# A change to a kernel

A Trainium2 kernel in raw Bass. Each change is traced through the code before it is run; then its result is given, and at the end why.

## The inputs

From the reference program:

~~~python
D_MODEL = 1024
BATCH = 1
SEQ = 256
DEPTH = 2
HEAD_DIM = 64
MLA_HEADS = 8
MLA_Q_RANK = 256
MLA_KV_RANK = 128
MLA_NOPE = 64
MLA_ROPE = 32
MLA_V = 64
DSA_HEADS = 4
IDX_HEADS = 8
IDX_DIM = 32
DSA_TOPK_MAX = 256
DIL_CONFIGS = ((128, 1), (512, 4), (2048, 16))
DIL_HEADS = 4
MIX_WIDTH = (MLA_HEADS + DSA_HEADS + DIL_HEADS) * HEAD_DIM
ROPE_THETA = 500000.0
ROT_HEAD_DIMS = HEAD_DIM // 4
ROT_IDX_DIMS = IDX_DIM // 4
Q_BLOCK = 128
N_GROUPS = 4
EXPERTS_PER_GROUP = 8
TOP_K_IN_GROUP = 2
EXPERT_HIDDEN = 256
DEEPNORM_ALPHA = (2.0 * DEPTH) ** 0.25
DEEPNORM_BETA = (8.0 * DEPTH) ** -0.25
LN_EPS = 1e-5
RMS_EPS = 1e-6
NEG_INF = -1e30
IN_SPLITS = (MLA_Q_RANK, MLA_KV_RANK, MLA_ROPE,
             DSA_HEADS * HEAD_DIM, HEAD_DIM, HEAD_DIM,
             IDX_HEADS * IDX_DIM, IDX_DIM, IDX_HEADS,
             3 * len(DIL_CONFIGS) * DIL_HEADS * HEAD_DIM)
IN_COLS = sum(IN_SPLITS)
GRID_W = 64
CTX_LEN = 256
N_MIXERS = 3
D_FF = 4 * D_MODEL
GLA_HEADS = 4
def setup_inputs(seed=0):
    out = dict(first_inputs(seed))
    for name, value in second_inputs(seed + 1).items():
        if name != "x":
            out[name + "_2"] = value
    return out
def setup_inputs(seed=0):
    import zlib
    import numpy as np
    out = dict(_drawn_inputs(seed))
    spreads = {}
    factors = {'mla_q_norm': 8.0,
     'mla_kv_norm': 8.0,
     'router_group_b': 8.0,
     'router_expert_b': 7.84,
     'gla_b_a2_2': 5.053,
     'gla_norm_2': 23.309,
     'ssd_conv_b_2': 8.0,
     'ssd_d_2': 8.0,
     'ssd_norm_2': 27.277}
    for name, (base, spread) in spreads.items():
        noise = np.random.default_rng([zlib.crc32(name.encode()), seed]).standard_normal(out[name].shape)
        drawn = base * np.exp(spread * noise) if base else spread * noise
        out[name] = __import__('jax').numpy.asarray(drawn.astype(out[name].dtype))
    for name, factor in factors.items():
        out[name] = (out[name] * factor).astype(out[name].dtype)
    return out
~~~

## The kernel

This version passes the check below. Parts that the changes do not touch are left out, as marked.

~~~python
import math
from contextlib import ExitStack
import numpy as np
import concourse.bass as bass
from concourse import mybir
F32 = mybir.dt.float32
F32R = mybir.dt.float32r
I32 = mybir.dt.int32
ALU = mybir.AluOpType
ACT = mybir.ActivationFunctionType
AX = mybir.AxisListType.X
P = 128
D = 1024
KT = D // P
SEQ = 256
# ... lines 16 to 27 left out
CHUNK = 512
# ... lines 29 to 32 left out
QUADS, MQ, PAIR = 12, 8, 256
PAIRS = QUADS // 2
STEPS_E = [(0, None), (1, 8), (2, None), (3, 9), (4, None), (5, 10), (6, 11), (7, None)]
TURN_OF = {q: n for n, q in enumerate(q for step in STEPS_E for q in step if q is not None)}
GATHER_IN = {0: 4, 1: 1, 3: 2, 4: 5, 5: 3}
GATHERS = [0] + list(GATHER_IN.values())
MC_IOTA, MC_LT, MC_ONE, MC_E32, MC_OVR, MC_THR, MC_J, MC_PAIR, MC_PQ = 0, 256, 384, 512, 544, 576, 584, 600, 606
# ... lines 40 to 81 left out
class Ring:
# ... lines 83 to 89 left out
    def bank(self, key):
        return self.at[key][0]
    def claim(self, eng, key, l=0, step=0):
        b, i = self.at[key]
        eng.wait_ge(self.empty[b], l * self.uses[b] + (i + 1) + step)
    def filled(self, eng, key, l=0, step=0):
        b, i = self.at[key]
        eng.wait_ge(self.full[b], l * self.uses[b] + (i + 2) + step)
    def read(self, eng, key, l=0, step=0):
# ... lines 99 to 102 left out
    def read_done(self, ins, key):
        ins.then_inc(self.empty[self.at[key][0]], 1)
def plan_block1(full, empty):
# ... lines 106 to 129 left out
    for n, k in enumerate(keys):
# ... lines 131 to 137 left out
    for a, o in STEPS_E:
        r.plan(("gu", a), 4)
        if o is not None:
# ... lines 141 to 145 left out
        if o is not None:
            r.plan(("hT", o), 7)
        for n in range(2):
            r.plan(("d", a, n), (6 if o is None else 4) + n)
        if o is not None:
# ... lines 151 to 156 left out
def block1(nc, io, c, XA, W, WLO, next_landed, dram_ada):
    X = XA[:, 0:TT, :]
    with ExitStack() as ctx:
        place = [ctx]
        def sb(name, shape, dt=F32):
            return place[0].enter_context(nc.sbuf_tensor(name, shape, dt))
        def sem(name):
            return ctx.enter_context(nc.semaphore(name))
        ident, tab = c["ident"], c["tab"]
        bank = c["banks"]
# ... lines 167 to 175 left out
        M8 = sb("M8", [P, 8])
        DW = sb("DW", [P, 3, TT, 3, 4])
        RT = sb("RT", [P, 6, TT, NROUT])
        BN = sb("BN", [P, TT, 2, 6])
        MV = sb("MV", [P, TT, 2])
# ... lines 181 to 186 stand in the diff
        with ExitStack() as low:
            XTH = low.enter_context(nc.sbuf_tensor("XTH", [P, KT, SEQ], F32R))
            XTL = low.enter_context(nc.sbuf_tensor("XTL", [P, KT, SEQ], F32R))
        QT = sb("QT", [P, 2, 4, SEQ])
# ... lines 191 to 193 left out
        with ExitStack() as low:
            WDH0 = low.enter_context(nc.sbuf_tensor("WDH0", [P, KT, CHUNK], F32R))
# ... lines 196 to 205 left out
        with ExitStack() as low:
            WDH = [WDH0, low.enter_context(nc.sbuf_tensor("WDH1", [P, KT, CHUNK], F32R))]
        CQT = sb("CQT", [P, 3, SEQ])
        O = sb("O", [P, TT, D])
# ... lines 210 to 216 left out
        WC = sb("WC", [P, 4, 2, D])
# ... lines 218 to 226 left out
        SELG = sb("SELG", [P, TT, PAIR], F32R)
        DG = sb("DG", [P, 2, 2, TT, P])
        ranked = DG[:].rearrange("p a s t n -> p (a s t n)")[:, 0:5 * NEXP].rearrange("p (b e) -> p b e", e=NEXP)
        MS, MS2 = ranked[:, 0:2], ranked[:, 2:5]
# ... lines 231 to 238 stand in the diff
        empty = [sem(f"a_empty{b}") for b in range(8)]
        r = plan_block1(full, empty)
        w_in = [sem(f"a_dense_landed{s}") for s in range(2)]
# ... lines 242 to 264 left out
        hot_rdy = sem("a_hot_experts")
        slot_rdy, wsel_rdy = sem("a_slots"), sem("a_pair_weights")
        diag_rdy = sem("a_diagonals")
        ids_rdy = sem("a_overflow_ids")
# ... lines 269 to 274 stand in the diff
        arow = sem("a_ada_rows")
        ctx_in = sem("a_context_rows")
        vec_in, cond_rdy = sem("a_condition_vectors"), sem("a_condition_ready")
        arow_st, acol_in = sem("a_ada_rows_stored"), sem("a_ada_columns")
# ... lines 279 to 288 left out
        block = ctx.enter_context(nc.Block())
# ... lines 290 to 295 left out
        def chunk_src(l, n, half):
            if n < N_IN:
                c0, c1 = n * CHUNK, min(IN_COLS, (n + 1) * CHUNK)
# ... lines 299 to 307 left out
            n0 = (n - MIX0) * CHUNK
            src = io["w_o"].rearrange("l (k p) n -> l p k n", p=P)[bass.ds(l, 1), :, 4 * half:4 * half + 4, n0:n0 + CHUNK]
            return one(src), WD[:, n % 2, 4 * half:4 * half + 4, :]
        def width(n):
            return min(CHUNK, IN_COLS - n * CHUNK)
# ... lines 313 to 315 left out
        def _(sp):
            for s in full + empty + used + [combined]:
                sp.sem_inc(s, 1)
            sp.sem_inc(start, 1)
            with sp.Fori(0, DEPTH, 1) as l:
                for n in range(MIX0):
                    if n >= 2:
                        r.filled(sp, last_use[n - 2], l)
                    else:
                        sp.wait_ge(used[0], l * QUADS + 1)
# ... lines 326 to 330 left out
                for u in range(12):
                    for half in range(2):
                        r.filled(sp, free[2 * u + half] if u < 3 else ("ada", u - 3), l)
                        sp.dma_start(ada_half(u, half), one(ada_src[bass.ds(l, 1), :, 4 * half:4 * half + 4, u * CHUNK:(u + 1) * CHUNK])
# ... lines 335 to 341 left out
                def load(q, k):
                    sp.wait_ge(used[k], l * QUADS + (TURN_OF[q] + 1))
                    if q == 0:
                        sp.nop(nofuse=True)
# ... lines 346 to 352 left out
                sp.nop(nofuse=True)
                load(0, 0)
                for q in range(1, MQ):
                    for k in range(3):
                        load(q, k)
            sp.wait_ge(used[0], DEPTH * QUADS + 1)
            for n, key in enumerate(list(after)[0:SLOTS]):
                for half in range(2):
                    sp.dma_start(W[:, n, 4 * half:4 * half + 4, 0:after[key].width],
                                 after[key].src[:, 4 * half:4 * half + 4, :]).then_inc(next_landed[n], 16)
        @block.gpsimd
        def _(pool):
            pool.wait_ge(start, 1)
            pool.dma_start(c["vecs"][:, :, 0], io["c_2"][0].rearrange("(k p) -> p k", p=P), allow_slow_non_contiguous=True).then_inc(vec_in, 16)
            pool.dma_start(c["vecs"][:, :, 1], io["c_ctx_2"].rearrange("(k p) -> p k", p=P), allow_slow_non_contiguous=True).then_inc(vec_in, 16)
            pool.wait_ge(abias_zero, 1)
            pool.wait_ge(w_in[1], 32)
            pool.dma_start(MASK[:], io["masks"]).then_inc(mask_in, 16)
            pool.dma_start(RC[:], io["route"]).then_inc(mask_in, 16)
            pool.dma_start(XA[:, 2:4, :], io["ctx_2"][0].rearrange("(t p) n -> p t n", p=P)).then_inc(ctx_in, 16)
            with pool.Fori(0, DEPTH, 1) as l:
                lay = bass.ds(l, 1)
                pool.wait_ge(w_in[1], l * 16 * NCH + 32)
                pool.nop(nofuse=True)
                pool.wait_ge(x_ready, 2 * TT * l + TT)
                pool.nop(nofuse=True)
                for j in range(4):
                    pool.dma_start(ABIAS[32 * j:32 * j + 2],
                                   io["ada_b_2"].rearrange("l (n j x) -> l j n x", j=4, x=P)[lay, j].partition_broadcast(2).rearrange("p o n x -> p (o n) x")
                                   ).then_inc(abias_in, 16)
                pool.dma_start(GN[:, 0:QR].unsqueeze(1), io["mla_q_norm"][lay, :].partition_broadcast(P)).then_inc(consts_in, 16)
                pool.dma_start(GN[:, QR:QR + KVR].unsqueeze(1), io["mla_kv_norm"][lay, :].partition_broadcast(P)).then_inc(consts_in, 16)
# ... lines 385 to 392 left out
                for n, name in enumerate(("ln1_g", "ln1_b")):
                    pool.dma_start(LN[:, n, :].unsqueeze(1), io[name][lay, :].partition_broadcast(P)).then_inc(ln_in, 16)
                pool.wait_ge(arow, l + 1)
                pool.nop(nofuse=True)
# ... lines 397 to 400 left out
                pool.nop(nofuse=True)
# ... lines 402 to 408 left out
                for t in range(TT):
                    pool.wait_ge(xh_done, TT * l + t + 1)
                    pool.nop(nofuse=True)
                    last = nc.gpsimd.tensor_tensor(XL[:, t], X[:, t, :].rearrange("p (n k) -> p k n", k=KT), XH[:, t].bitcast(F32),
                                                   ALU.subtract)
                last.then_inc(xl_done, 1)
                pool.wait_ge(x_ready, 2 * TT * l + 2 * TT)
                pool.nop(nofuse=True)
                for n, name in enumerate(("ln2_g", "ln2_b")):
# ... lines 418 to 420 left out
        def _(pe):
            pe.wait_ge(start, 1)
            def turn(l, key, blocks, step=P):
                r.claim(pe, key, l)
                pe.nop(nofuse=True)
                for j, src in enumerate(blocks):
# ... lines 427 to 513 left out
            def project(l, n, t):
# ... lines 515 to 520 left out
                for k in range(KT):
                    if t == 0 and k % 2 == 0:
                        pe.wait_ge(u_lo, l * PER + 4 * (n - 1) + k // 2 + 1)
                        pe.nop(nofuse=True)
                    hi, lo = WDH[n % 2][:, k, 0:w], WDL[:, n % 2, k, 0:w]
                    for z, (x, a) in enumerate(((XTH, hi), (XTL, hi), (XTH, lo))):
# ... lines 527 to 532 left out
            def ranks(l):
# ... lines 534 to 536 left out
                pe.nop(nofuse=True)
                keep_busy(key, 4)
                pe.wait_ge(hot_rdy, l + 1)
                pe.nop(nofuse=True)
                before, ones = RC[:, MC_LT:MC_LT + P], RC[:, MC_ONE:MC_ONE + P]
# ... lines 542 to 544 left out
            def gather(l, j):
                if j == 0:
                    r.claim(pe, ("ga", 0, 0), l)
                    pe.nop(nofuse=True)
                    keep_busy(("ga", 0, 0), 4)
                pe.wait_ge(selg_rdy, l * PAIRS + (GATHERS.index(j) + 1))
                for half in range(4):
                    key = ("ga", j, half)
                    r.claim(pe, key, l)
                    for k in (2 * half, 2 * half + 1):
                        for t in range(TT):
                            for part, x in enumerate((XH, XL)):
# ... lines 557 to 560 left out
            def weights_landed(l, k, i):
                per = 64 if k == 2 else 128
                done = [q for q in TURN_OF if TURN_OF[q] <= TURN_OF[i]]
                pe.wait_ge(landed[k], l * (32 * MQ + per * (QUADS - MQ)) + sum(32 if q < MQ else per for q in done))
            def gate_up(l, a, o, between):
                quads = (a,) if o is None else (a, o)
# ... lines 567 to 569 left out
                for q in quads:
                    key = ("gu", q)
                    xg = XG[0 if q < MQ else 1]
                    for part in range(2):
# ... lines 574 to 581 left out
                        if part == 0:
                            last.then_inc(used[0], 1)
                            if between is not None and q == a:
# ... lines 585 to 588 left out
            def rows(l):
                for n in range(2):
# ... lines 591 to 593 left out
                    for s in range(2):
                        for t in range(TT):
                            c0 = (2 * s + t) * P
                            last = nc.tensor.matmul(bank[r.bank(key)][:, c0:c0 + P], RC[:, MC_ONE:MC_ONE + P],
                                                    DG[:, n, s, t, :], start=True, stop=True)
                    r.fill_done(last, key)
            def turn_hidden(l, i):
                r.read(pe, ("gu", i), l)
                turn(l, ("hT", i), [H[i // MQ][:, f, :] for f in range(2)])
            def down(l, i):
                r.read(pe, ("hT", i), l)
                weights_landed(l, 2, i)
                for n in range(2):
                    key = ("d", i, n)
                    r.claim(pe, key, l)
                    for f in range(2):
                        for g in range(4):
                            last = nc.tensor.matmul(bank[r.bank(key)][32 * g:32 * g + 32, :],
                                                    H[i // MQ][:, f, 32 * g:32 * g + 32],
                                                    WC[:, g, f, n * CHUNK:(n + 1) * CHUNK], start=(f == 0), stop=(f == 1))
                    r.fill_done(last, key)
                pe.drain().then_inc(used[2], 1)
            def combine(l, i):
                pe.wait_ge(swt_rdy, l * QUADS + (TURN_OF[i] + 1))
                for n in range(2):
                    r.read(pe, ("d", i, n), l)
                for t in range(TT):
                    for n in range(2):
# ... lines 622 to 629 stand in the diff
                    last.then_inc(combined, 1)
                else:
                    pe.drain().then_inc(combined, 1)
            with pe.Fori(0, DEPTH, 1) as l:
                for n in range(N_IN):
                    w = min(CHUNK, IN_COLS - n * CHUNK)
# ... lines 636 to 702 left out
                for n in range(2):
                    m = MIX0 + n
                    pe.wait_ge(w_in[m % 2], l * 16 * NCH + 32 * (m // 2) + 32)
                    for t in range(TT):
                        dense(l, ("mix", n, t), [XT[:, k, t * P:(t + 1) * P] for k in range(KT)],
                              [WD[:, m % 2, k, :] for k in range(KT)], CHUNK)
# ... lines 709 to 722 left out
                for a, o in STEPS_E:
# ... lines 724 to 727 left out
                    if o is not None:
# ... lines 729 to 739 left out
        def _(act):
            act.wait_ge(start, 1)
            def copy(l, key, dst, src, func=ACT.Copy):
                r.filled(act, key, l)
                r.read_done(nc.scalar.activation(dst, src, func), key)
# ... lines 745 to 775 left out
            with act.Fori(0, DEPTH, 1) as l:
# ... lines 777 to 780 left out
                for h in range(2):
                    nc.scalar.activation(XTH[:, 4 * h:4 * h + 4, :], XT[:, 4 * h:4 * h + 4, :], ACT.Copy).then_inc(xt_hi, 1)
                def high_weights(n):
                    act.wait_ge(w_in[n % 2], l * 16 * NCH + 32 * (n // 2) + 32)
                    act.nop(nofuse=True)
                    for q in range(4):
                        nc.scalar.activation(WDH[n % 2][:, 2 * q:2 * q + 2, 0:width(n)], WD[:, n % 2, 2 * q:2 * q + 2, 0:width(n)],
                                             ACT.Copy).then_inc(u_hi, 1)
# ... lines 789 to 802 left out
                for t in range(TT):
                    key = ("cT", t)
                    copy(l, key, CQT[:, :, t * P:(t + 1) * P], bank[r.bank(key)][:, 0:384].rearrange("p (k n) -> p k n", k=3))
                for n in range(2):
                    for t in range(TT):
                        key = ("q", n, t)
                        copy(l, key, QM[:, t, n * 384:(n + 1) * 384], bank[r.bank(key)][:, 0:384])
                for n in range(2):
                    for t in range(TT):
# ... lines 812 to 814 left out
                        nc.scalar.activation(KM[:, t, 4 * n:4 * n + 4, 0:NOPE], b[:, :, 0:NOPE], ACT.Copy)
                        r.read_done(nc.scalar.activation(
                            VM[:, t, 256 * n:256 * n + 256].rearrange("p (h d) -> p h d", h=4), b[:, :, NOPE:], ACT.Copy), key)
                for t in range(TT):
                    for h in range(2):
                        key = ("qiT", t, h)
                        copy(l, key, QIT[0:IDX_D, 4 * h:4 * h + 4, t * P:(t + 1) * P],
                             bank[r.bank(key)][0:IDX_D, :].rearrange("p (h n) -> p h n", h=4))
                copy(l, ("kiT",), KIT[:], bank[r.bank(("kiT",))][0:IDX_D, 0:SEQ])
                for t in range(TT):
                    n = (t + 1) * P
                    per = 4 if t == 0 else 2
                    for j in range(IDX_H // per):
                        key = ("rel", t, j)
                        copy(l, key, (REL0, REL)[t][:, j * per:(j + 1) * per, 0:n],
                             bank[r.bank(key)][:, 0:per * n].rearrange("p (h n) -> p h n", h=per), ACT.Relu)
                group_copies(l, 0)
                def weights_of(u):
                    n = (u % 2 + 1) * P
                    act.wait_ge(smax, l * 12 + (u + 1))
                    for h in range(4):
                        last = nc.scalar.activation(PR[:, u % 3, h, 0:n], PR[:, u % 3, h, 0:n], ACT.Exp,
                                                    bias=MX[:, u, h:h + 1], scale=1.0, accum_out=SM[:, u, h:h + 1])
                    last.then_inc(pexp, 1)
                weights_of(0)
                for u in range(12):
# ... lines 841 to 847 left out
                    if t == 0:
                        key = ("pT", u, 0)
                        copy(l, key, PT[:, 0, :, 0:P], bank[r.bank(key)][:, :].rearrange("p (h n) -> p h n", h=4))
                    else:
                        for j in range(2):
                            key = ("pT", u, j)
                            copy(l, key, PT[:, 1, 2 * j:2 * j + 2, :], bank[r.bank(key)][:, :].rearrange("p (h n) -> p h n", h=2))
# ... lines 855 to 860 left out
                def high_rows(l, t):
                    act.wait_ge(x_ready, 2 * TT * l + TT + t + 1)
                    nc.scalar.activation(XH[:, t], X[:, t, :].rearrange("p (n k) -> p k n", k=KT), ACT.Copy).then_inc(xh_done, 1)
# ... lines 864 to 875 left out
                for n, rdy in enumerate((slot_rdy, wsel_rdy)):
                    act.wait_ge(rdy, l + 1)
                    for s in range(2):
                        for t in range(TT):
                            by = SLOT[:, s, t:t + 1] if n == 0 else ST[:, 36 + 2 * s + t:37 + 2 * s + t]
                            last = nc.scalar.activation(DG[:, n, s, t, :], ident[:], ACT.Copy, scale=by)
                    last.then_inc(diag_rdy, 1)
                def overflow_load(q, k, ids, on):
                    act.wait_ge(used[k], l * QUADS + (TURN_OF[q] + 1))
                    act.nop(nofuse=True)
# ... lines 886 to 889 left out
                def silu(q):
                    key = ("gu", q)
                    r.filled(act, key, l)
                    nc.scalar.activation(SG[q // MQ][:], bank[r.bank(key)][:, 0:EH], ACT.Silu).then_inc(silu_rdy, 1)
                def turned(q):
# ... lines 895 to 901 stand in the diff
                            act.wait_ge(ids_rdy, l + 1)
                            act.nop(nofuse=True)
                        tiles = [4 * (o - MQ) + g for g in range(4)]
                        ids = [nc.scalar.value_load(OVI[0:1, j:j + 1], min_val=0, max_val=NEXP - 1) for j in tiles]
# ... lines 906 to 909 left out
                    if o is not None:
                        silu(o)
                    if a == 0:
                        for n in range(2):
                            key = ("row", n)
                            copy(l, key, ROW[:, 2 * n:2 * n + 2, :], bank[r.bank(key)][:, :].rearrange("p (s n) -> p s n", s=2))
                    turned(a)
                    if o is not None:
                        turned(o)
                    if o is not None:
                        overflow_load(o, 2, ids, on)
                    outputs(a)
                    if o is not None:
                        act.wait_ge(combined, l * QUADS + (TURN_OF[o] + 1))
# ... lines 924 to 930 left out
        def _(v):
            v.wait_ge(start, 1)
            TMP = [PR[:, 0, :, :].rearrange("p h n -> p (h n)"), PR[:, 1, :, :].rearrange("p h n -> p (h n)")]
            def rope(src, heads, half, f0):
# ... lines 935 to 940 left out
                v.nop(nofuse=True)
# ... lines 942 to 947 left out
                nc.vector.tensor_tensor(x1, tmp[0], tmp[1], ALU.subtract)
                return nc.vector.tensor_tensor(x2, tmp[2], tmp[3], ALU.add)
            def add_out(l, key, t, n):
                xs = X[:, t, n * CHUNK:(n + 1) * CHUNK]
                r.filled(v, key, l)
                r.read_done(nc.vector.scalar_tensor_tensor(xs, xs, ALPHA, bank[r.bank(key)][:, :], ALU.mult, ALU.add), key)
                v.drain()
                nc.vector.bn_stats(BN[:, t, n, :], xs)
            def layer_norm(l, nth, t):
# ... lines 957 to 961 left out
                v.nop(nofuse=True)
                nc.vector.scalar_tensor_tensor(X[:, t, :], X[:, t, :], MV[:, t, 0:1], LN[:, 0, :], ALU.subtract, ALU.mult)
                v.wait_ge(sq_out, 5 * l + 2 * nth + t + 1)
                v.nop(nofuse=True)
# ... lines 966 to 969 left out
            def soften(l, u):
# ... lines 971 to 977 left out
                for j in range(t + 1):
                    key = ("s", u, j)
                    r.filled(v, key, l)
                    r.read_done(nc.vector.scalar_tensor_tensor(
# ... lines 982 to 985 left out
                nc.vector.tensor_reduce(MX[:, u, :], PR[:, u % 3, :, 0:n], AX, ALU.max)
                v.drain()
                nc.vector.tensor_scalar(MX[:, u, :], MX[:, u, :], -1.0, None, ALU.mult).then_inc(smax, 1)
            def take_out(l, u):
# ... lines 990 to 993 left out
                if 2 <= g < 5:
                    return r.read_done(nc.vector.tensor_copy(OG[:, t, g - 2, :], src), key)
# ... lines 996 to 999 left out
                r.read_done(nc.vector.tensor_tensor(
                    O[:, t, c0:c0 + 256].rearrange("p (h d) -> p h d", h=4), src.rearrange("p (h d) -> p h d", h=4),
                    bc(ST[:, 24:28], 2, HD), ALU.mult), key)
            def gathered(l, j, half):
                key = ("ga", j, half)
                r.filled(v, key, l)
                r.read_done(nc.vector.tensor_copy(XG[j // 4][:, 2 * half:2 * half + 2, :],
                                                  bank[r.bank(key)][:, :].rearrange("p (k n) -> p k n", k=2)), key)
            def gather_selector(l, j):
                iota = RC[:, MC_IOTA:MC_IOTA + PAIR]
                for t in range(TT):
                    nc.vector.tensor_scalar(SELT[:, t, :], iota, SLOTP[:, j, t:t + 1], None, ALU.is_equal)
                v.drain()
                for t in range(TT):
                    last = nc.vector.scalar_tensor_tensor(SELG[:, t, :], iota, SLOTP[:, j, TT + t:TT + t + 1], SELT[:, t, :],
# ... lines 1015 to 1025 stand in the diff
                rank = bank[r.bank(key)][:, 0:TT * NEXP].rearrange("p (t e) -> p t e", t=TT)
                count = bank[r.bank(key)][:, TT * NEXP:(TT + 1) * NEXP]
                nc.vector.tensor_tensor(NGT, bc(count, 2, 7), bc(RC[:, MC_THR:MC_THR + 7], 1, NEXP), ALU.is_gt)
                nc.vector.tensor_tensor(RS[:, 0], rank, bc(RC[:, MC_E32:MC_E32 + NEXP], 1, TT), ALU.add)
                v.drain()
                nc.vector.tensor_reduce(OV[:, 0, :], NGT, AX, ALU.add)
                v.drain()
                nc.vector.tensor_tensor_scan(OV[:, 1, :], RC[:, MC_ONE:MC_ONE + NEXP], OV[:, 0, :], 0.0, ALU.mult, ALU.add)
                v.drain()
                nc.vector.tensor_tensor(OV[:, 2, :], OV[:, 1, :], OV[:, 0, :], ALU.subtract)
                v.drain()
                nc.vector.scalar_tensor_tensor(OV[:, 3, :], OV[:, 2, :], 32.0, RC[:, MC_OVR:MC_OVR + NEXP], ALU.mult, ALU.add)
                v.drain()
                r.read_done(nc.vector.scalar_tensor_tensor(RS[:, 1], rank, 32.0, bc(OV[:, 3, :], 1, TT), ALU.is_ge, ALU.mult), key)
# ... lines 1040 to 1044 left out
                nc.vector.tensor_reduce(SLOT[:], RSEL[:], AX, ALU.add).then_inc(slot_rdy, 1)
                v.drain()
                nc.vector.tensor_tensor(SLOTP[:], bc(SLOT[:].rearrange("p s t -> p (s t)"), 1, PAIRS),
                                        bc(RC[:, MC_PAIR:MC_PAIR + PAIRS], 2, 2 * TT), ALU.subtract)
                v.drain()
            def overflow_ids(l):
                j16 = RC[0:1, MC_J:MC_J + 16]
# ... lines 1052 to 1055 left out
                nc.vector.tensor_reduce(IDF[:, 0:16], IDC, AX, ALU.add)
                v.drain()
                nc.vector.tensor_scalar(IDF[:, 0:16], IDF[:, 0:16], NEXP - 1.0, None, ALU.min)
                v.drain()
                nc.vector.tensor_copy(OVI[:], IDF[:]).then_inc(ids_rdy, 1)
            v.drain().then_inc(x_ready, TT)
            nc.vector.memset(ST[:, 9:10], 1.0).then_inc(sq_in, 1)
            nc.vector.memset(ABIAS[:], 0.0).then_inc(abias_zero, 1)
            v.wait_ge(mask_in, 32)
            v.wait_ge(ctx_in, 16)
            with v.Fori(0, DEPTH, 1) as l:
                def low_weights(n):
                    for q in range(4):
                        v.wait_ge(u_hi, l * PER + 4 * (n - 1) + q + 1)
                        v.nop(nofuse=True)
                        nc.vector.tensor_tensor(WDL[:, n % 2, 2 * q:2 * q + 2, 0:width(n)], WD[:, n % 2, 2 * q:2 * q + 2, 0:width(n)],
                                                WDH[n % 2][:, 2 * q:2 * q + 2, 0:width(n)].bitcast(F32), ALU.subtract).then_inc(u_lo, 1)
                for h in range(2):
                    v.wait_ge(xt_hi, 2 * l + h + 1)
                    v.nop(nofuse=True)
                    nc.vector.tensor_tensor(XTL[:, 4 * h:4 * h + 4, :], XT[:, 4 * h:4 * h + 4, :], XTH[:, 4 * h:4 * h + 4, :].bitcast(F32),
                                            ALU.subtract)
# ... lines 1078 to 1081 left out
                for t in range(TT):
                    for j, (c0, c1) in enumerate(((C_CQ, C_CKV), (C_CKV, C_KPE))):
# ... lines 1084 to 1092 left out
                for t in range(TT):
                    for j, (c0, c1) in enumerate(((C_CQ, C_CKV), (C_CKV, C_KPE))):
# ... lines 1095 to 1130 left out
                def index_best(t, rounds):
                    sc, mask, n = index_span(t)
                    for _ in range(rounds):
                        nc.vector.max(M8[:], sc)
                        v.drain()
                        nc.vector.match_replace(sc, M8[:], sc, TAKEN)
                        v.drain()
                def index_mask(t):
                    sc, mask, n = index_span(t)
                    nc.vector.tensor_scalar(sc, sc, 0.5 * TAKEN, NEG, ALU.is_gt, ALU.mult)
# ... lines 1141 to 1148 left out
                for u in range(12):
# ... lines 1150 to 1153 left out
                    r.read_done(nc.vector.tensor_tensor(AROW[:, u, :], bank[r.bank(key)][:, 0:P], ABIAS[:, u, :], ALU.add), key)
# ... lines 1155 to 1167 left out
                    if u == 9:
# ... lines 1169 to 1172 left out
                        nc.vector.tensor_tensor(DW[:, 0], bc(DW[:, 2, :, 0, :], 2, 3),
                                                MX[:, 4:10, :].rearrange("p (g t) h -> p t g h", g=3), ALU.subtract).then_inc(dilm, 1)
                    if u == 10:
# ... lines 1176 to 1178 left out
                        nc.vector.tensor_reduce(DW[:, 2, :, 0, :], DW[:, 0].rearrange("p t g h -> p t h g"), AX, ALU.add)
# ... lines 1180 to 1199 left out
                for t in range(TT):
                    key = ("rout", t)
                    r.filled(v, key, l)
                    r.read_done(nc.vector.tensor_tensor(RT[:, 0, t, :], bank[r.bank(key)][:, 0:NROUT], RB[:], ALU.add), key)
# ... lines 1204 to 1214 left out
                nc.vector.tensor_reduce(gmax, lg, AX, ALU.max)
                nc.vector.tensor_reduce(best1, le4, AX, ALU.max)
# ... lines 1217 to 1223 left out
                nc.vector.tensor_reduce(gone, ghot, AX, ALU.max)
                nc.vector.tensor_reduce(one_of, hot1, AX, ALU.max)
# ... lines 1226 to 1230 left out
                nc.vector.tensor_tensor(RT[:, 1, :, 0:GROUPS], lg, bc(gmax, 2, GROUPS), ALU.subtract).then_inc(rexp_in, 1)
                v.drain()
                nc.vector.tensor_reduce(best2, rest, AX, ALU.max)
                v.wait_ge(arow_st, l * 64 + 64)
                v.nop(nofuse=True)
# ... lines 1236 to 1239 left out
                nc.vector.tensor_tensor(best1, best2, best1, ALU.subtract)
# ... lines 1241 to 1244 left out
                nc.vector.tensor_reduce(one_of, hot2, AX, ALU.max)
                nc.vector.tensor_reduce(ST[:, 18:20], best1, AX, ALU.add).then_inc(rexp_in, 1)
# ... lines 1247 to 1256 left out
                nc.vector.tensor_reduce(ST[:, 32:34], RT[:, 1, :, 0:GROUPS], AX, ALU.add)
# ... lines 1258 to 1270 left out
                def hidden(q):
                    key = ("gu", q)
                    v.wait_ge(silu_rdy, l * QUADS + (TURN_OF[q] + 1))
# ... lines 1274 to 1284 stand in the diff
                    if o is not None:
                        hidden(o)
                    if a == 0:
# ... lines 1288 to 1296 stand in the diff
                            gathered(l, GATHER_IN[a], half)
                    if a + 1 in GATHER_IN:
                        gather_selector(l, GATHER_IN[a + 1])
                for t in range(TT):
# ... lines 1301 to 1303 left out
def setup(nc, io, c, X):
    ident, snake, ramp, tab = c["ident"], c["snake"], c["ramp"], c["tab"]
    with ExitStack() as ctx:
        def sb(name, shape, dt=F32):
            return ctx.enter_context(nc.sbuf_tensor(name, shape, dt))
# ... lines 1309 to 1314 left out
        angles_in = ctx.enter_context(nc.semaphore("setup_positions_loaded"))
        loaded = ctx.enter_context(nc.semaphore("setup_loaded"))
        reduced = ctx.enter_context(nc.semaphore("setup_reduced"))
        block = ctx.enter_context(nc.Block())
# ... lines 1319 to 1328 left out
        def _(v):
# ... lines 1330 to 1338 left out
            nc.vector.tensor_scalar(turns[:], turns[:], big, None, ALU.subtract)
# ... lines 1340 to 1358 left out
def constants(nc, ctx):
    def sb(name, shape):
        return ctx.enter_context(nc.sbuf_tensor(name, shape, F32))
    c = {"ident": sb("ident", [P, P]), "snake": sb("snake_perm", [P, P]), "ramp": sb("ramp", [P, 8]),
         "tab": sb("tab", [P, 2, TT, NFREQ]), "cond": sb("cond", [P, KT, 32]), "vecs": sb("vecs", [P, KT, 2]), "acols": sb("acols", [P, DEPTH, 4, KT, 2])}
    c["banks"] = [ctx.enter_context(nc.psum_tensor(f"bank{b}", [P, 512], F32)) for b in range(8)]
# ... lines 1365 to 1377 left out
ADA = 6 * D
class Stage:
    def __init__(self, src, width, last):
        self.src, self.width, self.last = src, width, last
# ... lines 1382 to 1524 left out
def block2(nc, io, c, XA, W, WLO, landed, dram_cum, dram_ada):
    with ExitStack() as ctx:
        def sb(name, shape, dt=F32):
            return ctx.enter_context(nc.sbuf_tensor(name, shape, dt))
        def sem(name):
            return ctx.enter_context(nc.semaphore(name))
        ident, snake, bank = c["ident"], c["snake"], c["banks"]
# ... lines 1532 to 1540 left out
        NGC = sb("NGC", [P, 2 * KT])
# ... lines 1542 to 1551 left out
        with ExitStack() as mlp:
            def ml(name, shape, dt=F32R):
                return mlp.enter_context(nc.sbuf_tensor(name, shape, dt))
# ... lines 1555 to 1748 left out
        def _(sp):
# ... lines 1750 to 1752 left out
            for n, key in enumerate(order):
# ... lines 1754 to 1769 left out
                if n >= SLOTS and old == ("gg", 1):
                    for a in range(2):
                        for s in range(2):
                            sp.dma_start(MB[:, a, s, :], dram_ada[0, s, (2 + 3 * a) * D:(3 + 3 * a) * D].partition_broadcast(P)).then_inc(mb_in, 16)
        @block.gpsimd
        def _(pool):
# ... lines 1776 to 1786 left out
            def gains_load():
                pool.wait_ge(x_rdy, X_LN[1])
                for a in range(2):
                    pool.dma_start(MB[:, a, 0, :], dram_ada[1, 0, (2 + 3 * a) * D:(3 + 3 * a) * D].partition_broadcast(P)).then_inc(mb2_in, 16)
            def low_piece(p):
                pool.wait_ge(g_hi, p + 1)
                nc.gpsimd.tensor_tensor(gp_low(p), gp_raw(p), gp_high(p).bitcast(F32), ALU.subtract).then_inc(g_lo, 1)
# ... lines 1794 to 1834 left out
        def _(pe):
# ... lines 1836 to 1972 left out
            def head_pre(h):
# ... lines 1974 to 1980 left out
                for z in range(2):
                    key = ("A", h, z)
                    r.claim(pe, key)
                    for ch in range(4):
                        sl = slice(ch * P, (ch + 1) * P)
# ... lines 1986 to 2204 left out
        def _(act):
            act.wait_ge(start, 1)
            def copy(key, dst, src, func=ACT.Copy, **kw):
                r.filled(act, key)
                r.read_done(nc.scalar.activation(dst, src, func, **kw), key)
# ... lines 2210 to 2221 left out
            def split(tag, s, lay, kind, high, js=range(4)):
                sl = slice(s * SEQ, (s + 1) * SEQ)
                for j in js:
# ... lines 2225 to 2231 left out
                    nc.scalar.activation(high[:, 2 * j:2 * j + 2, sl], UT[:, 2 * j:2 * j + 2, sl], ACT.Copy).then_inc(high_done, 1)
            def high_parts(i, q0, q1):
                for q, (kind, b, *rest) in tuple(enumerate(STEPS_F))[q0:q1]:
# ... lines 2235 to 2239 left out
                    nc.scalar.activation(piece_view(WPH, q), piece_src(i, q), ACT.Copy).then_inc(hi_done, 1)
# ... lines 2241 to 2244 left out
            def high_piece(p):
# ... lines 2246 to 2250 left out
                nc.scalar.activation(gp_high(p), gp_raw(p), ACT.Copy).then_inc(g_hi, 1)
# ... lines 2252 to 2306 left out
            def out_high(k):
                key = ("uT", "o0", k)
                r.filled(act, key)
                nc.scalar.activation(XHO[:, k, :], bank[r.bank(key)][:, :], ACT.Copy, scale=GGAIN[:, k % 2:k % 2 + 1]).then_inc(go_hi, 1)
# ... lines 2311 to 2355 left out
            nc.scalar.activation(PHI[:, 2, :, 0:2 * SH], W[:, n % SLOTS, :, 0:2 * SH], ACT.Copy).then_inc(dt_hi, 1)
            split("m1", 1, 1, 0, XHI)
            def conv_high(m):
# ... lines 2359 to 2363 left out
                nc.scalar.activation(PHI[:, m % 3], W[:, n % SLOTS, :, (m % 4) * P:(m % 4 + 1) * P], ACT.Copy).then_inc(conv_hi, 1)
# ... lines 2365 to 2446 left out
            def turned_out(g):
# ... lines 2448 to 2450 left out
                for q in range(2):
                    k = 2 * g + q
                    last = nc.scalar.activation(XTOK[:, 2 + q, g * SEQ:(g + 1) * SEQ], b[:, q * SEQ:(q + 1) * SEQ], ACT.Copy,
                                                scale=NGC[:, k:k + 1])
# ... lines 2455 to 2476 left out
        def _(v):
# ... lines 2478 to 2487 left out
            def normalize(nsq, t0, t1):
# ... lines 2489 to 2492 left out
                for t in range(t0, t1):
                    nc.vector.tensor_scalar(XA[:, t, :], XA[:, t, :], MV[:, t, 0:1], ST[:, 32 + t:33 + t],
                                            ALU.subtract, ALU.mult).then_inc(x_rdy, 1)
# ... lines 2496 to 2500 left out
            def lows(s, high, low, done, first):
                sl = slice(s * SEQ, (s + 1) * SEQ)
                for j in range(4):
                    v.wait_ge(high_done, first + 4 * s + j + 1)
                    nc.vector.tensor_tensor(low[:, 2 * j:2 * j + 2, sl], UT[:, 2 * j:2 * j + 2, sl], high[:, 2 * j:2 * j + 2, sl].bitcast(F32),
                                            ALU.subtract).then_inc(done, 1)
            def residual(name, args, nt, a, nsq, scale=None, between=None):
                v.wait_ge(*((mb_in, 64) if name == "gy" else (mb2_in, 32)))
                for n in range(2):
                    sl = slice(n * CHUNK, (n + 1) * CHUNK)
# ... lines 2511 to 2536 left out
            def low_part(i, q):
                v.wait_ge(hi_done, 64 * i + q + 1)
                nc.vector.tensor_tensor(piece_view(WPL, q), piece_src(i, q), piece_view(WPH, q).bitcast(F32),
                                        ALU.subtract).then_inc(lo_done, 1)
            def ffn(i, nt):
# ... lines 2542 to 2556 left out
                def sums(b, n):
                    if nt == 2 and b < NB - 1:
                        return
                    sl = slice(n * CHUNK, (n + 1) * CHUNK)
# ... lines 2561 to 2755 left out
            for lay, kind, n in ((0, 2, 0), (1, 0, 1), (1, 2, 2)):
                shift, scale = acols[:, lay, kind], acols[:, lay, kind + 1]
# ... lines 2758 to 2775 left out
            nc.vector.tensor_tensor(WLO[:, n, :, 0:2 * SH], W[:, n, :, 0:2 * SH], PHI[:, 2, :, 0:2 * SH].bitcast(F32),
                                    ALU.subtract).then_inc(dt_lo, 1)
# ... lines 2778 to 2781 left out
            def conv_low(m):
                w = (slice(None), number[("sc", m // 4)] % SLOTS, slice(None), slice((m % 4) * P, (m % 4 + 1) * P))
                v.wait_ge(conv_hi, m + 1)
                nc.vector.tensor_tensor(WLO[w], W[w], PHI[:, m % 3].bitcast(F32), ALU.subtract).then_inc(conv_lo, 1)
# ... lines 2786 to 2915 left out
            nc.vector.tensor_reduce(ST[:, 2:4], RMS[:], AX, ALU.add).then_inc(rms_rdy, 1)
# ... lines 2917 to 2937 left out
def hybrid_kernel(nc, io, out):
    with ExitStack() as ctx:
# ... lines 2940 to 2944 left out
        landed = [ctx.enter_context(nc.semaphore(f"b_weights_landed{s}")) for s in range(SLOTS)]
        X = XA[:, 0:TT, :]
# ... lines 2947 to 2953 left out
        stored = ctx.enter_context(nc.semaphore("stored"))
# ... lines 2955 to 2974 left out
~~~

## The check

Each version is built for the chip and then run in the instruction-level simulator with its race detector on. The run must end, and the outputs must be finite and agree with the reference within bounds. A version can fail by a data race, a semaphore race, a deadlock, NaN or inf, wrong values, a read of memory that it has not written, or a refusal by the build. The simulator fills memory that was never written with NaN and refuses most reads of bytes that still belong to an earlier tile.

## Change 1, to the kernel above

~~~diff
--- before.py
+++ after.py
@@ -181,6 +181,9 @@
         LN = sb("LN", [P, 2, D])
         RC = sb("RC", [P, MC_COLS])
         OVI = sb("OVI", [1, 32], I32)
+        with ExitStack() as low:
+            YLO = low.enter_context(nc.sbuf_tensor("YLO", [P, D], F32R))
+            SWT = low.enter_context(nc.sbuf_tensor("SWT", [P, 2, SEQ], F32))
         ABIAS = sb("ABIAS", [P, 12, P])
         place[0] = ExitStack()
         U = sb("U", [P, TT, IN_COLS])
@@ -231,8 +234,9 @@
         ROW = sb("ROW", [P, 4, SEQ])
         SG = [sb(f"SG{s}", [P, EH]) for s in range(2)]
         H = [sb(f"H{s}", [P, 2, P]) for s in range(2)]
-        Y = sb("Y", [P, D])
-        SWT = sb("SWT", [P, 2, SEQ])
+        Y = sb("Y", [P, D], F32R)
+        HOT = sb("HOT", [P, 2, SEQ], F32R)
+        WCOL = M8[:, 0:2]
         NGT = SWT[:].rearrange("p s n -> p (s n)")[:, 0:7 * NEXP].rearrange("p (e m) -> p e m", m=7)
         after = plan_chunks(io)
         full = [sem(f"a_full{b}") for b in range(8)]
@@ -269,6 +273,7 @@
         selg_rdy = sem("a_gather_selector")
         silu_rdy = sem("a_silu")
         swt_rdy = sem("a_scatter_selector")
+        y_high = sem("a_expert_rows_high_part")
         combined = sem("a_quad_combined")
         start = sem("a_counters_started")
         abias_zero, abias_in = sem("a_ada_bias_cleared"), sem("a_ada_bias")
@@ -622,8 +627,10 @@
                         key = ("y", t, n)
                         if i == 0:
                             r.claim(pe, key, l)
-                        last = nc.tensor.matmul(bank[r.bank(key)][:, :], SWT[:, 0, t * P:(t + 1) * P], Y[:, n * CHUNK:(n + 1) * CHUNK],
-                                                start=(i == 0), stop=(i == MQ - 1), skip_group_check=True)
+                        for z, y in enumerate((Y, YLO)):
+                            last = nc.tensor.matmul(bank[r.bank(key)][:, :], HOT[:, TURN_OF[i] % 2, t * P:(t + 1) * P],
+                                                    y[:, n * CHUNK:(n + 1) * CHUNK], start=(i == 0 and z == 0),
+                                                    stop=(i == MQ - 1 and z == 1), skip_group_check=True)
                         if i == MQ - 1:
                             r.fill_done(last, key)
                 if i != MQ - 1:
@@ -895,7 +902,12 @@
                     key = ("hT", q)
                     copy(l, key, H[q // MQ][:], bank[r.bank(key)][:, 0:2 * P].rearrange("p (f n) -> p f n", f=2))
                 def outputs(q):
-                    copy(l, ("d", q, 0), Y[:, 0:CHUNK], bank[r.bank(("d", q, 0))][:, :])
+                    b = TURN_OF[q] % 2
+                    act.wait_ge(swt_rdy, l * QUADS + (TURN_OF[q] + 1))
+                    for n in range(2):
+                        r.filled(act, ("d", q, n), l)
+                        nc.scalar.activation(Y[:, n * CHUNK:(n + 1) * CHUNK], bank[r.bank(("d", q, n))][:, :], ACT.Copy,
+                                             scale=WCOL[:, b:b + 1]).then_inc(y_high, 1)
                 for a, o in STEPS_E:
                     if o is not None:
                         if o == MQ:
@@ -1015,11 +1027,16 @@
                                                           ALU.is_equal, ALU.add)
                 last.then_inc(selg_rdy, 1)
             def scatter_selector(l, i):
-                pq = RC[:, MC_PQ + i:MC_PQ + i + 1]
+                pq, b = RC[:, MC_PQ + i:MC_PQ + i + 1], TURN_OF[i] % 2
+                v.drain()
                 for s in range(2):
                     nc.vector.scalar_tensor_tensor(SWT[:, s, :], ROW[:, s, :], pq, ROW[:, 2 + s, :], ALU.is_equal, ALU.mult)
                 v.drain()
-                nc.vector.tensor_tensor(SWT[:, 0, :], SWT[:, 0, :], SWT[:, 1, :], ALU.add).then_inc(swt_rdy, 1)
+                nc.vector.tensor_tensor(SWT[:, 0, :], SWT[:, 0, :], SWT[:, 1, :], ALU.add)
+                v.drain()
+                nc.vector.tensor_reduce(WCOL[:, b:b + 1], SWT[:, 0, :], AX, ALU.add)
+                nc.vector.tensor_scalar(HOT[:, b, :], SWT[:, 0, :], 0.0, None, ALU.is_gt)
+                v.drain().then_inc(swt_rdy, 1)
             def slots(l):
                 key = ("rank",)
                 r.filled(v, key, l)
@@ -1274,11 +1291,15 @@
                     r.read_done(nc.vector.tensor_tensor(H[q // MQ][:], SG[q // MQ][:].rearrange("p (n f) -> p f n", f=2),
                                                         bank[r.bank(key)][:, EH:2 * EH].rearrange("p (n f) -> p f n", f=2), ALU.mult), key)
                 def outputs(q):
-                    key = ("d", q, 1)
-                    r.filled(v, key, l)
-                    r.read_done(nc.vector.tensor_copy(Y[:, CHUNK:], bank[r.bank(key)][:, :]), key)
+                    b = TURN_OF[q] % 2
+                    for n in range(2):
+                        key, sl = ("d", q, n), slice(n * CHUNK, (n + 1) * CHUNK)
+                        v.wait_ge(y_high, l * 2 * QUADS + 2 * TURN_OF[q] + n + 1)
+                        v.nop(nofuse=True)
+                        r.read_done(nc.vector.scalar_tensor_tensor(YLO[:, sl], bank[r.bank(key)][:, :], WCOL[:, b:b + 1],
+                                                                   Y[:, sl].bitcast(F32), ALU.mult, ALU.subtract), key)
                 def scatter(q):
-                    v.wait_ge(combined, l * QUADS + (TURN_OF[q] + 1))
+                    v.wait_ge(combined, l * QUADS + max(TURN_OF[q], 1))
                     scatter_selector(l, q)
                 for a, o in STEPS_E:
                     hidden(a)
@@ -1288,9 +1309,10 @@
                         for n in range(2):
                             r.read(v, ("row", n), l)
                     scatter(a)
+                    if o is not None:
+                        scatter(o)
                     outputs(a)
                     if o is not None:
-                        scatter(o)
                         outputs(o)
                     if a in GATHER_IN:
                         for half in (1, 3):
~~~

### Trace

1. The diff, in order.
- Allocation: YLO [P,1024] F32R and SWT [P,2,256] F32 enter a `low` stack that closes before `ABIAS = sb("ABIAS", [P, 12, P])`.
- Late buffers: Y becomes F32R, HOT [P,2,256] F32R replaces SWT, and WCOL is `M8[:, 0:2]`.
- Semaphore `y_high` is added.
- PE `combine`: two matmuls (Y, YLO) against `HOT[:, TURN_OF[i] % 2]` for each y bank.
- ACT `outputs`: both d halves go into Y, scaled by WCOL, with no `read_done`.
- `scatter_selector`: builds SWT, then WCOL and HOT.
- DVE `outputs`: YLO = d*WCOL - Y, with `read_done` on both halves.
- `scatter` waits on combined `max(TURN_OF[q], 1)`, and `scatter(o)` moves before `outputs(a)`.

2. Space and aliasing. YLO is 4096 bytes and SWT 2048, together 6144; ABIAS is 12*128*4 = 6144. The closed stack therefore puts ABIAS exactly over both. Y plus HOT is 6144, as Y plus SWT was, so later addresses stay put.

3. Can YLO or SWT destroy a live ABIAS? In a layer, ABIAS is read by DVE in the `for u in range(12)` loop (`AROW[:, u, :] ... ABIAS[:, u, :]`). The first alias write is NGT in `slots`, later on DVE and behind drains such as the one before the `best2` reduce. Reloading for l=1 is behind `pool.wait_ge(x_ready, 2 * TT * l + TT)`, which is 3*TT = 6. Two come from the start, two from the first norm and two from the last norm of layer 0. That norm follows `add_out`, which waits for the y fills, so PE has finished its last YLO reads and DVE its SWT accesses. No race here.

4. The memset of ABIAS runs once, and the DMAs refill only partitions 32j and 32j+1. In layer 1 the other partitions hold YLO/SWT remains. Do those reach a result? They are written and finite, and enter AROW rows on the same partitions. The store lines are left out; `arow_st` counts 64 per layer, four DMAs, which matches four groups. The load puts two meaningful rows in each group, and `dram_ada[.., s, ..]` is read for the two s values. The junk rows have no printed consumer.

5. Turns from STEPS_E: 0:0; 1,8:1,2; 2:3; 3,9:4,5; 4:6; 5,10:7,8; 6,11:9,10; 7:11. HOT and WCOL alternate with turn parity.

6. Does the weaker combined wait let DVE overwrite a HOT half that PE reads? `combined` starts at 1, so value l*12+T means T-1 combines of the layer, through turn T-2. Turn 2 waits for 2: combine 0 is done, and HOT[0] is free. Turn 11 waits for 11: turns 0 to 9 are done. Turns 0 and 1 wait for l*12+1, so all of the previous layer is done. Turn T-1 uses the other half. The bound is exactly right.

7. WCOL. DVE writes turns 1 and 2 only after its own `outputs(0)`, whose `y_high` waits put ACT's scale reads of turn 0 in the past. At step (3,9), turns 4 and 5 follow outputs of turns 2 and 3. DVE's own earlier WCOL reads are fenced by the new leading `v.drain()`. M8's other use, `index_best`, is on DVE in the next layer after the final `y_high` wait. Both columns are written before ACT reads: `v.drain().then_inc(swt_rdy, 1)` follows reduce and compare, and ACT waits for swt_rdy T+1.

8. Drains in `scatter_selector`: SWT products, drain, sum, drain, reduce and compare, drain. The Trainium skill says a DVE drain of its own per op does not make a read-after-write safe, so these explicit ones matter; each dependent pair has one. The next call drains before it rewrites SWT.

9. y_high: two per turn, 24 per layer; ACT emits `outputs` in turn order. Turn 0 of layer 0 waits 1 and 2, turn 5 waits 11 and 12, turn 11 waits 23 and 24, and layer 1 starts at 25. One engine increments it, in order.

10. Is a d bank touched by ACT and DVE together? The Trainium skill makes reads by two engines of one bank and quadrant a collision. DVE reads bank n only after ACT's read of that n has incremented y_high; meanwhile ACT may read n=1, which `r.plan(("d", a, n), (...) + n)` puts in another bank. The bank returns to PE through DVE's `read_done`, which follows ACT's read. One increment per key remains.

11. Y and YLO are single. ACT overwrites Y for an o turn after `act.wait_ge(combined, l * QUADS + (TURN_OF[o] + 1))`, so combine of T-1 is done, and that combine itself waited for DVE's `read_done`, after DVE read Y. YLO of T follows y_high of T, so it inherits the order. For an a turn, ACT starts at the fill of ("d", a, 0); the PE order of `down(a)` against the previous combine sits in omitted lines, but the existing ACT write of Y's first half has this same dependency and the second half follows it in ACT order. The question can be pinned no further on the print; no printed line contradicts it.

12. Does PE see Y and YLO complete? `r.read(pe, ("d", i, n), l)` waits for the read_done on the instruction that writes YLO, which had waited for Y. HOT comes through `pe.wait_ge(swt_rdy, ...)`.

13. Cycles. In step (1,8): DVE does hidden 1 and 8, scatter 1 (combined 1), scatter 8 (combined 2, combine 0 only), then outputs(1). ACT's outputs(1) need swt_rdy 2 and the d fills. ACT's `overflow_load(o, 2, ...)` needs down(1), which needs hidden and turned rows, done before. Combine(1) needs DVE outputs(1); ACT outputs(8) need combine(1); DVE outputs(8) follow. Moving scatter(o) earlier needs only a combine of the previous step. No printed edge runs backwards.

14. Values. Each partition p of the selector has one (token, expert) pair by its slot, so the reduce over 256 tokens returns that pair's weight, and HOT marks the token. An empty slot gives 0 and 0. Is a negative weight possible? The printed subtractions and sums suggest softmax factors, thus positive; the final weight lines are left out. HOT of 0/1 is exact in F32R. Y rounded plus its residual matches the high/low scheme of XH and XL. Start is i=0,z=0 and stop i=7,z=1, each once per y bank.

15. Legality. ACT writes F32R and takes a [P,1] scale as in the diagonal copies; DVE writes F32R as in SELG, with only one PSUM tensor input (d) and Y in SBUF; the Trainium skill refuses neither. Both matmul operands are F32R, N=512, one bank. YLO is written on all partitions before its first read.

16. Weighing. The riskiest access is HOT under the relaxed wait; `max(TURN_OF[q], 1)` with a count starting at 1 closes it exactly. Next is the ABIAS overlay, closed by the x_ready wait and DVE order, with a remainder in unseen store lines. No fault was found; a pass is the forecast.

Verdict before the run: it passes the check (chance of passing: 82 in 100).

### Result

The version read memory that it had not written, or went out of bounds.

~~~text
RuntimeError: Attempt to read data for sbuf tensor ABIAS (id: 40) accessed memory that's potentially conflicting with
  - YLO (line 185, 
~~~

## Trying a fix

The message, cut after "YLO (line 185,", reports a read of ABIAS on bytes last written as YLO. Change 1 put YLO (4096 bytes) and SWT (2048) under ABIAS (12*128*4 = 6144). The order is: one memset of ABIAS before the loop, layer 0's AROW additions, then SWT and YLO writes on all partitions. In layer 1 the pool reloads only `ABIAS[32 * j:32 * j + 2]`, eight partitions, while `ABIAS[:, u, :]` reads all 128. Step 4 saw the remains but judged only their values; the check judges whose bytes they are. The other 120 partitions must be written as ABIAS in every layer, before the pool's DMAs. A memset at the top of the DVE loop does this without extra space, and the pool must wait for it.

~~~diff
--- before.py
+++ after.py
@@ -379,4 +379,6 @@
                 lay = bass.ds(l, 1)
                 pool.wait_ge(w_in[1], l * 16 * NCH + 32)
+                pool.nop(nofuse=True)
+                pool.wait_ge(abias_zero, l + 2)
                 pool.nop(nofuse=True)
                 pool.wait_ge(x_ready, 2 * TT * l + TT)
@@ -1082,4 +1084,5 @@
             v.wait_ge(ctx_in, 16)
             with v.Fori(0, DEPTH, 1) as l:
+                nc.vector.memset(ABIAS[:], 0.0).then_inc(abias_zero, 1)
                 def low_weights(n):
                     for q in range(4):
~~~

The early memset must stay, since DVE waits for `mask_in`, which follows the pool's wait for 1. The loop adds counts 2 and 3, matching `l + 2`. Layer 1's memset follows `add_out`, whose y fills end PE's YLO reads, and DVE's drained SWT accesses. The pool's DMAs follow the memset. No space is added and no wait runs backwards. The remaining risk is a fault in the new handoffs that layer 1's stop hid, likely at Y. Chance of passing: 80 in 100.

The patched version passed the check.

The run confirms that rewriting the whole tile in layer 1 cures the refused read and that `l + 2` matches the counts; it was not run on a chip. The words "must be written as ABIAS in every layer" go too far: in layer 0 the early memset already covers all partitions, so the second one and its wait are surplus there. Change 1 stays whole; layer 1's bias DMAs give up starting before DVE's memset. The feared handoff at Y showed no fault.

## Why change 1 failed

The rule that decides is the check's own: most reads of bytes that still belong to an earlier tile are refused, whatever becomes of the value. It applies partition by partition, so a DMA that refills some rows gives back only those rows. That the AROW addition at u = 0 is the read that stopped the run is likely; the message, as printed, names the tensors and not the reading instruction. Before the change no printed tile was laid over ABIAS inside the loop, so the one memset before it lasted for both layers.

On a chip the stale rows would be finite, and bias reaches only two rows per group, so likely only the checker objects; not run.

The trace in hindsight. Step 4 had the facts and closed them wrongly. It observed that "the DMAs refill only partitions 32j and 32j+1", then asked only whether the remains reach a result: "The junk rows have no printed consumer." The read itself is printed, `AROW[:, u, :] ... ABIAS[:, u, :]`. Step 16 then treated the overlay as a matter of order, closed by the `x_ready` wait; order does not give bytes back to a tile.

The byte totals of step 2 and the ordering of step 3 recount correctly, and the patched version relies on both. Step 15 stated that YLO is written on all partitions before its first read; the same test on ABIAS in layer 1 would have found the fault.

To carry over. When a new buffer is laid over one that is cleared once before a loop, check that each later trip rewrites, before its reads, every byte they cover, even in rows whose values are never used.
